# A change to a kernel

A Trainium2 kernel in raw Bass. Each change is traced through the code before it is run; then its result is given, and at the end why.

## The inputs

From the reference program:

~~~python
D_MODEL = 1024
BATCH = 1
SEQ = 256
DEPTH = 2
HEAD_DIM = 64
HEADS_PER_GROUP = 8
DILATION_GROUPS = ((128, 1), (512, 4), (2048, 16))
N_GROUPS = len(DILATION_GROUPS)
N_ATTN_HEADS = N_GROUPS * HEADS_PER_GROUP
QKV_WIDTH = N_ATTN_HEADS * HEAD_DIM
ATTN_OUT = HEADS_PER_GROUP * HEAD_DIM
CONV_WIDTH = D_MODEL
CONV_K = 3
D_FF = ((8 * D_MODEL // 3) + 127) // 128 * 128
IN_WIDTH = 3 * QKV_WIDTH + 3 * CONV_WIDTH + 2 * D_MODEL
NUM_BUCKETS = 32
MAX_DISTANCE = 2048
BLOCK = 128
N_SUB = 3
EPS = 1e-6
NEG_INF = -1e30
MLSTM_INNER = 2 * D_MODEL
MLSTM_HEADS = 4
MLSTM_HEAD_DIM = MLSTM_INNER // MLSTM_HEADS
MLSTM_CONV = 4
QKV_BLOCK = 4
MLSTM_CHUNK = 128
S5_GROUP = 16
S5_GROUPS = D_MODEL // S5_GROUP
S5_STATE = 64
S5_CHUNK = 128
DT_MIN = 0.001
DT_MAX = 0.1
D_FF_2 = 2816
N_EXPERTS = 8
TOP_K = 2
N_EVEN = (DEPTH + 1) // 2
N_ODD = DEPTH // 2
DEEPNORM_ALPHA = (2 * DEPTH) ** 0.25
DEEPNORM_BETA = (8 * DEPTH) ** -0.25
LN_EPS = 1e-5
_drawn_inputs = setup_inputs
def setup_inputs(seed=0):
    out = dict(first_inputs(seed))
    for name, value in second_inputs(seed + 1).items():
        if name != "x":
            out[name + "_2"] = value
    return out
def setup_inputs(seed=0):
    import zlib
    import numpy as np
    out = dict(_drawn_inputs(seed))
    spreads = {}
    factors = {'ada_b_2': 3.736,
     'ln_mix_g_2': 3.49,
     'ln_mix_b_2': 3.45,
     'ln_ffn_g_2': 3.708,
     'ln_ffn_b_2': 3.578,
     'mlstm_conv_b_2': 8.0,
     'mlstm_norm_w_2': 8.0,
     'mlstm_skip_2': 8.0,
     's5_lambda_re_2': 64.0,
     's5_lambda_im_2': 64.0,
     's5_b_re_2': 64.0,
     's5_b_im_2': 62.944,
     's5_c_re_2': 41.848,
     's5_c_im_2': 59.536,
     's5_log_dt_2': 60.096,
     's5_b_glu_2': 8.0}
    for name, (base, spread) in spreads.items():
        noise = np.random.default_rng([zlib.crc32(name.encode()), seed]).standard_normal(out[name].shape)
        drawn = base * np.exp(spread * noise) if base else spread * noise
        out[name] = __import__('jax').numpy.asarray(drawn.astype(out[name].dtype))
    for name, factor in factors.items():
        out[name] = (out[name] * factor).astype(out[name].dtype)
    return out
~~~

## The kernel

This version passes the check below. Parts that the changes do not touch are left out, as marked.

~~~python
from contextlib import ExitStack
import numpy as np
import concourse.bass as bass
from concourse import mybir
F32 = mybir.dt.float32
U32 = mybir.dt.uint32
I32 = mybir.dt.int32
ALU = mybir.AluOpType
ACT = mybir.ActivationFunctionType
AX = mybir.AxisListType.X
P = 128
D = 1024
S = 256
DEPTH = 2
DT = D // P
# ... lines 16 to 18 left out
HG = 8
NG = 3
# ... lines 21 to 25 left out
MT = 16
# ... lines 27 to 32 left out
YB = (5, 6, 4, 7)
# ... lines 34 to 44 left out
SLOTS = 3
WIDE = 2 * FT * P
BANKS = 8
LIN = 4
NARROW = 96
class Linear:
    def __init__(self, chunks, groups, width, source, adas=0, **also):
        self.chunks, self.groups, self.width, self.source = chunks, groups, width, source
        self.adas, self.also = adas, also
        self.full, self.free = [0] * LIN, [0] * LIN
        self.at = []
        for j in range(chunks):
            row = []
            for m in range(groups):
                b = (j * groups + m) % LIN
                row.append((b, self.full[b], self.free[b]))
                self.free[b] += 1
                if m < groups - 1:
                    self.full[b] += 1
            self.at.append(row)
            if j == SLOTS - 1:
                self.per_full, self.per_free = list(self.full), list(self.free)
        self.order = [(kind, n) for n in range(max(chunks, adas))
                      for kind, many in (("ada", adas), ("main", chunks)) if n < many]
        both = bool(chunks and adas)
        self.rounds = (min(chunks, adas) if both else max(chunks, adas)) // SLOTS
        self.step = 2 if both else 1
    def counts(self):
        c = {"chunk": self.chunks + self.adas, "of " + self.source: self.chunks, **self.also}
        for b in range(LIN):
            c[f"full{b}"] = self.full[b]
            c[f"free{b}"] = self.free[b]
        if self.adas:
            c["of ada"] = self.adas
        return c
class Rounds:
    def __init__(self, rounds, chunks, depth, source):
# ... lines 82 to 84 left out
        self.at, n = [], 0
        for groups in chunks:
# ... lines 87 to 94 left out
            self.at.append(row)
        self.groups = n
    def counts(self):
        c = {"chunk": self.rounds * SLOTS, "of " + self.source: self.rounds}
        for b in range(LIN):
            c[f"full{b}"] = self.rounds * self.per_full[b]
# ... lines 101 to 112 left out
def uses(**banks):
    c = {}
    for name, n in banks.items():
        c[f"full{name[1:]}"] = n
        c[f"free{name[1:]}"] = n
    return c
def with_(counts, **more):
    return {**counts, **more}
# ... lines 121 to 128 stand in the diff
        "load_x": with_(uses(b0=1, b1=1, b2=1, b3=1), cond_in=16, cond_set=1),
        "bias_rows": uses(b4=1),
        "ada0": Linear(0, 4, 32 * P, "none", adas=6),
    }
    layer = {
        "norm0": norm, "up0": up("up", 6), "down0": down("down"),
        "norm1": norm,
        "qk": Linear(6, 4, 32 * P, "w_qk", 6), "v": Linear(3, 4, 32 * P, "w_v"),
        "logits0": logits,
        "ccch": Linear(4, 4, 32 * P, "w_ccch"),
        "mix0": mix, "logits1": logits,
        "cb": Linear(2, 4, 32 * P, "w_cb"), "gate_a": Linear(2, 4, 32 * P, "w_gates"),
        "mix1": mix, "logits2": logits,
        "gate_b": Linear(2, 4, 32 * P, "w_gates"), "conv_out": Linear(2, 4, 32 * P, "w_conv_out"),
        "mix2": mix, "combine": with_(uses(b6=1, b7=1), shift=1, weights=1, mixed=1),
        "attn_out": Linear(1, 8, 32 * P, "w_attn_out", merged=1),
        "wo": Linear(2, 4, 32 * P, "w_o"), "cond": {"cond_in": 16, "cond_set": 1},
        "norm2": norm, "up2": up("up", 6), "down2": down("down"),
    }
    second = {
        "final_norm": with_(norm, h=0),
        "mod3": {"h": DT},
        "xm": Linear(4, 4, 32 * P, "m_xm", 3), "z": Linear(4, 4, 32 * P, "m_z", 3),
        "mconv": {"conv": MT, "xc": 1},
        "q": Linear(1, 16, 16 * P, "m_q"), "k": Linear(1, 16, 16 * P, "m_k"),
        "vT": Linear(1, 16, 16 * P, "m_v"), "vtok": Linear(1, 8, 16 * P, "m_v_again"),
        "gates": with_(uses(b4=1, b5=1), gate_logs=1, rows=1),
        "rows_t": with_(uses(b4=1, b5=1, b6=1), floor=1, decays=1),
# ... lines 157 to 170 stand in the diff
    expert = {
        "gather": with_(uses(b4=2, b5=3, b6=2, b7=2), picked=1),
# ... lines 173 to 179 stand in the diff
        self.stage, self.base, self.period = {}, {}, {}
        total = {}
        for part, times in stages():
            start, run = dict(total), dict(total)
            for name, what in part.items():
                self.stage[name] = what
                self.base[name] = dict(run)
                for k, n in (what.counts() if not isinstance(what, dict) else what).items():
# ... lines 188 to 195 left out
class Place:
    def __init__(self, plan, name, rep=0):
        self.name, self.what, self.rep = name, plan.stage[name], rep
        self.base, self.period = plan.base[name], plan.period[name]
    def of(self, signal, k=0, i=0, per=0):
        n = self.base.get(signal, 0) + k
        for reg, step in ((self.rep, self.period.get(signal, 0)), (i, per)):
            if isinstance(reg, int):
                n = n + reg * step
            elif step:
                n = reg * step + n
        return n
    def slot(self, pos, i=0, step=1):
        n = self.base.get("chunk", 0) + pos
        use = n // SLOTS
        for reg, per in ((self.rep, self.period["chunk"] // SLOTS), (i, step)):
            if isinstance(reg, int):
                use = use + reg * per
            elif per:
                use = reg * per + use
        return n % SLOTS, use
def walk(p, loop, main=None, ada=None):
    lin, do = p.what, {"main": main, "ada": ada}
# ... lines 219 to 234 left out
def at(i, step, k):
    return i * step + k if not isinstance(i, int) else i * step + k
# ... lines 237 to 240 left out
    def one(self):
        self.n += 1
        return 1
    def count(self, but=0):
        n = self.n - but
        for reg, step in self.rounds:
            n = reg * step + n
        return n
# ... lines 249 to 270 left out
def build(nc, dram, out, periods):
    plan = Plan()
    with ExitStack() as ctx:
        sb = lambda name, shape, dt=F32: ctx.enter_context(nc.sbuf_tensor(name, shape, dt))
        sem = lambda name: ctx.enter_context(nc.semaphore(name))
        psum = ctx.enter_context(nc.psum_tensor("psum", [P, BANKS * 512], F32))
        bank = lambda b: psum[:, b * 512:(b + 1) * 512]
        half = lambda b, k=0: psum[:, b * 512 + k * S:b * 512 + (k + 1) * S]
        ring = sb("ring", [P, SLOTS, WIDE])
        x = sb("x_t", [P, DT, S])
# ... lines 281 to 284 left out
        ones = sb("ones", [P, P])
# ... lines 286 to 290 left out
        mod1 = sb("mod1", [P, 6 * DT])
        gain = sb("gain", [P, DT])
        rms = sb("rms", [P, S])
# ... lines 294 to 302 left out
        count = sb("count", [1, NE], I32)
# ... lines 304 to 364 left out
        signal = {k: sem(k.replace(" ", "_")) for k in sorted(plan.total)
                  if k != "chunk" and not k.startswith("of ")}
        bank_free = [signal[f"free{b}"] for b in range(BANKS)]
        bank_full = [signal[f"full{b}"] for b in range(BANKS)]
        chunk_in = [sem(f"chunk_in{s}") for s in range(SLOTS)]
        chunk_done = [sem(f"chunk_done{s}") for s in range(SLOTS)]
        small_in = sem("small_in")
        ones_set = sem("ones_set")
        rows_out = sem("rows_out")
        table_out = sem("table_out")
        s5_in = sem("s5_in")
        route_in = sem("route_in")
        mgate_in = sem("mgate_in")
# ... lines 378 to 384 stand in the diff
        block = ctx.enter_context(nc.Block())
        def place(name, rep=0):
            return Place(plan, name, rep)
        def reads(p, b, k=0, i=0, per=0):
            return p.of(f"free{b}", k + 1, i, per)
        def products(p, b, k=0, i=0, per=0):
            return p.of(f"full{b}", k + 1, i, per)
        def last_ada(p):
            return p.slot(p.what.order.index(("ada", p.what.adas - 1)))
        def group_end(p, j, m, i, where):
            if m == p.what.groups - 1:
                return chunk_done[where[0]], where[1] + 2
            b, k, _ = p.what.at[j][m]
            return bank_full[b], products(p, b, k, i, 0 if isinstance(i, int) else p.what.per_full[b])
        def round_end(p, c, m, i, after=0):
            n, b, k, _ = p.what.at[c][m]
            if m == len(p.what.at[c]) - 1:
                slot, use = p.slot(c, i)
                return chunk_done[slot], use + after + 2
            return bank_full[b], products(p, b, k + after * p.what.per_full[b], i, p.what.per_full[b])
        @block.sync
        def _(sp):
            for dst, src in ((x_tok, dram["x"]), (ident[:, :], dram["ident"]), (vec[:, :], dram["vec"]),
# ... lines 408 to 411 left out
                sp.dma_start(dst, src).then_inc(small_in, 16)
            def stream(p):
                def load(source, width):
                    def chunk(n, i, where):
                        slot, use = where
                        src = dram[source][p.of("of " + source, n, i, SLOTS)]
                        sp.wait_ge(chunk_done[slot], use + 1)
                        sp.dma_start(ring[:, slot, 0:width], src).then_inc(chunk_in[slot], 16)
                    return chunk
                walk(p, loop_on(sp), load(p.what.source, p.what.width), load("ada", 32 * P))
            def stream_rounds(p):
                lin = p.what
                with sp.Fori(0, lin.rounds) as i:
                    src = dram[lin.source][p.of("of " + lin.source, 0, i, 1)]
                    for c, (lo, hi) in enumerate(zip(lin.edges, lin.edges[1:])):
                        slot, use = p.slot(c, i)
                        sp.wait_ge(chunk_done[slot], use + 1)
                        sp.dma_start(ring[:, slot, 0:hi - lo], src[:, lo:hi]).then_inc(chunk_in[slot], 16)
            def stream_sides(p):
                down = p.what
                for side in range(2):
                    src = dram[down.source][p.of("of " + down.source, side)]
                    for part, (lo, hi) in enumerate(zip(down.edges, down.edges[1:])):
                        slot, use = p.slot(side * down.parts + part)
                        sp.wait_ge(chunk_done[slot], use + 1)
                        sp.dma_start(ring[:, slot, 0:(hi - lo) * 512], src[:, lo * 512:hi * 512]).then_inc(chunk_in[slot], 16)
            for part, times in stages():
# ... lines 439 to 445 left out
                elif times > 1:
# ... lines 447 to 457 left out
        def _(pe):
# ... lines 459 to 463 left out
            def close(ins, p, j, m, slot):
                b = p.what.at[j][m][0]
                if m == p.what.groups - 1:
                    ins.then_inc(chunk_done[slot], 1)
                else:
                    ins.then_inc(signal[f"full{b}"], 1)
            def linear(p, moving, ready=None):
                lin = p.what
                depth = lin.width // P // lin.groups
                def chunk(j, i, where):
                    slot = chunk_landed(where)
                    for m in range(lin.groups):
                        b, _, k_free = lin.at[j][m]
                        pe.wait_ge(bank_free[b], reads(p, b, k_free, i, 0 if isinstance(i, int) else lin.per_free[b]))
                        for k in range(depth):
                            if ready and j == 0 and m == 0:
                                pe.wait_ge(signal["h"], ready.of("h", k + 1))
                            w = ring[:, slot, (m * depth + k) * P:(m * depth + k + 1) * P]
                            mm = pe.matmul(half(b), w, moving(k, j * lin.groups + m),
# ... lines 483 to 505 stand in the diff
                for k in range(DT):
                    pe.wait_ge(signal["squares"], p.of("squares", k + 1))
                    mm = pe.matmul(half(6), ones[:, :], h[:, k, :], start=(k == 0), stop=(k == DT - 1))
# ... lines 509 to 514 left out
            def v_product(p):
                for j in range(3):
                    slot = chunk_landed(p.slot(j))
                    for m in range(4):
                        b, _, k_free = p.what.at[j][m]
                        t, n = m // 2, m % 2
                        pe.wait_ge(bank_free[b], reads(p, b, k_free))
                        for k in range(DT):
                            mm = pe.matmul(half(b), h[:, k, t * P:(t + 1) * P],
# ... lines 524 to 526 left out
            def logits(p, g):
                for n in range(HG):
# ... lines 529 to 533 left out
                    pe.matmul(o[:, P:P + S], q[:, P:S], k, start=True, stop=True)\
                        .then_inc(signal[f"full{b}"], 1)
            def mix(p, g, lp):
                for n in range(HG):
# ... lines 538 to 543 left out
                    mm.then_inc(signal[f"full{b}"], 1)
# ... lines 545 to 559 left out
            def combine(p):
                pe.wait_ge(signal["mixed"], p.of("mixed", 1))
                for f in range(4):
# ... lines 563 to 568 left out
                    if f % 2:
                        mm.then_inc(signal[f"full{b}"], 1)
            pe.wait_ge(small_in, 128)
            p = place("load_x")
            for f in range(DT):
# ... lines 574 to 579 left out
                if f % 2:
                    mm.then_inc(signal[f"full{b}"], 1)
# ... lines 582 to 635 left out
            for t in range(TT):
                for k in range(3 * MT):
                    src = (mq, mk, mvt)[k // MT][:, k % MT, t * P:(t + 1) * P]
# ... lines 639 to 648 left out
            mm.then_inc(signal["full5"], 1)
# ... lines 650 to 658 left out
            for b in (5, 6):
# ... lines 660 to 663 left out
                mm.then_inc(signal[f"full{b}"], 1)
            p = place("scores")
            for n in range(MH):
# ... lines 667 to 671 left out
                mm.then_inc(signal[f"full{n}"], 1)
# ... lines 673 to 684 left out
            for n in range(MH):
                for t in range(TT):
# ... lines 687 to 691 left out
                    mm.then_inc(signal[f"full{b}"], 1)
            pe.wait_ge(signal["hn"], p.of("hn", 1))
            p = place("h_t")
            for f in range(MT):
# ... lines 696 to 701 left out
                if f % 2:
                    mm.then_inc(signal[f"full{b}"], 1)
# ... lines 704 to 781 left out
            pe.wait_ge(signal["h"], place("ln2").of("h", DT))
# ... lines 783 to 790 left out
            for t in range(TT):
                for f in range(DT):
# ... lines 793 to 796 left out
                    if f % 4 == 3:
                        mm.then_inc(signal[f"full{b}"], 1)
            p = place("router")
            pe.wait_ge(signal["gate"], p.of("gate", 1))
# ... lines 801 to 807 left out
            mm.then_inc(signal["full5"], 1)
# ... lines 809 to 888 left out
            pe.wait_ge(signal["h"], place("ln3").of("h", DT))
            for t in range(TT):
                for f in range(DT):
# ... lines 892 to 895 left out
                    if f % 4 == 3:
                        mm.then_inc(signal[f"full{b}"], 1)
        @block.scalar
        def _(act):
            steps = Steps(act, periods["act"])
            def evacuate(p, mine, do):
                lin = p.what
                def chunk(j, i, where):
                    for m in mine:
                        b, _, k = lin.at[j][m]
                        act.wait_ge(*group_end(p, j, m, i, where))
                        do(j, m, i, half(b)).then_inc(bank_free[b], 1)
                walk(p, loop_on(act), chunk)
            def gated(p, func, buf, bias_col=None):
                lin = p.what
                def chunk(j, i, where):
                    for m in (0, 2):
# ... lines 913 to 915 left out
                        act.activation(buf[:, m // 2, :], half(b), func).then_inc(bank_free[b], 1)
                walk(p, loop_on(act), chunk)
            def root(p, b):
                act.wait_ge(bank_free[b], reads(p, b, 0) + 1)
                act.activation(rms[:, :], rms[:, :], ACT.Sqrt).then_inc(signal["root"], 1)
            def norm(p):
                for k in range(DT):
                    act.wait_ge(bank_free[k % LIN], reads(p, k % LIN, k // LIN - 1))
                    act.activation(h[:, k, :], x[:, k, :], ACT.Square).then_inc(signal["squares"], 1)
                root(p, 5)
            def layer_norm(p):
                for k in range(DT):
                    act.wait_ge(signal["mean"], p.of("mean", k + 1))
                    act.activation(h[:, k, :], x[:, k, :], ACT.Square).then_inc(signal["squares"], 1)
# ... lines 930 to 952 left out
            for b in range(LIN):
                act.wait_ge(bank_free[b], reads(place("norm0", 0), b))
# ... lines 955 to 1007 left out
            act.activation(row(2), row(2), ACT.Exp, scale=-1.0).then_inc(act_done, steps.one())
# ... lines 1009 to 1012 left out
            act.activation(small[:, 32:40], small[:, 24:32], ACT.Exp, scale=-1.0).then_inc(signal["floor"], 1)
            act.wait_ge(bank_free[6], reads(p, 6, 0) + 1)
            act.activation(decay[:, :, :], decay[:, :, :], ACT.Exp, scale=-1.0).then_inc(signal["decays"], 1)
# ... lines 1016 to 1026 left out
            act.activation(turns_s, turns_s, ACT.Sin, scale=SIN_SCALE).then_inc(act_done, steps.one())
            act.activation(turns_c, turns_c, ACT.Sin, scale=SIN_SCALE).then_inc(signal["s5_trig"], 1)
# ... lines 1029 to 1032 left out
            act.activation(sin_s5, turn, ACT.Sin, scale=SIN_SCALE).then_inc(act_done, steps.one())
            act.wait_ge(act_done, steps.count())
            act.activation(cos_s5, cos_s5, ACT.Sin, bias=quarter, scale=-SIN_SCALE).then_inc(act_done, steps.one())
# ... lines 1036 to 1038 left out
            def inputs_in(g):
# ... lines 1040 to 1046 left out
                if g % 4 == 3:
                    act.sem_inc(chunk_in[slot], 16)
# ... lines 1049 to 1054 left out
            for half_of in range(2):
                f = slice(4 * half_of, 4 * half_of + 4)
                act.wait_ge(signal["h"], place("ln1").of("h", 4 * half_of + 4))
# ... lines 1058 to 1074 left out
            act.sem_inc(signal["k_set"], 1)
            for q in range(4):
                act.wait_ge(bank_full[YB[q]], products(p, YB[q]))
                for part in range(4):
                    for i in range(SB):
                        src = bank(YB[q])[32 * i:32 * i + 32, :].rearrange("p (f q b) -> p f q b", f=2, q=4)[:, :, part, :]
# ... lines 1081 to 1084 left out
                act.sem_inc(signal["gelu"], 1)
# ... lines 1086 to 1102 left out
            for e in steps.loop("expert", NE):
                p = place("gather", e)
                for f in range(0, DT, 2):
                    b = LIN + f % LIN
                    act.wait_ge(bank_full[b], products(p, b, f // LIN))
                    act.activation(h[:, f, :], half(b), ACT.Copy).then_inc(bank_free[b], 1)
                p = place("upE", e)
                lin = p.what
                with act.Fori(0, lin.rounds // 2) as i:
                    for c, members in enumerate(lin.at):
                        for m, (n, b, _, k) in enumerate(members):
                            act.wait_ge(*round_end(p, c, m, i))
                            act.activation(mid[:, at(i, lin.groups, n), :], half(b), ACT.Silu).then_inc(bank_free[b], 1)
                p = place("downE", e)
                for side in range(2):
                    slot, use = p.slot((side + 1) * p.what.parts - 1)
# ... lines 1119 to 1121 left out
            layer_norm(place("ln3"))
            p = place("store")
# ... lines 1124 to 1128 left out
        def _(dve):
# ... lines 1130 to 1145 left out
            def ada_next(p, col, bias_cols):
                n = 4 * p.what.adas
# ... lines 1148 to 1152 left out
            def evacuate(p, mine, do, sums=None):
                lin = p.what
                def chunk(j, i, where):
                    for m in mine:
                        dve.wait_ge(*group_end(p, j, m, i, where))
                        do(j, m, i, half(lin.at[j][m][0])).then_inc(bank_free[lin.at[j][m][0]], 1)
                walk(p, loop(p), chunk, sums)
            def gated(p, buf, dst, sums=None):
                lin = p.what
                def chunk(j, i, where):
                    for m in (1, 3):
                        b, _, k = lin.at[j][m]
                        dve.wait_ge(*group_end(p, j, m, i, where))
                        dve.wait_ge(bank_free[b - 1], reads(p, b - 1, lin.at[j][m - 1][2], i, 0 if isinstance(i, int) else lin.per_free[b - 1]) + 1)
# ... lines 1167 to 1177 stand in the diff
            def scale_x():
                dve.tensor_scalar(x[:, :, :], x[:, :, :], ALPHA, None, ALU.mult).then_inc(dve_done, steps.one())
                dve.wait_ge(dve_done, steps.count())
            def mean_square(p, b, eps):
                dve.wait_ge(bank_full[b], products(p, b))
                dve.tensor_scalar(rms[:, :], half(b), 1.0 / D, eps, ALU.mult, ALU.add).then_inc(bank_free[b], 1)
                dve.wait_ge(signal["root"], p.of("root", 1))
                dve.reciprocal(rms[:, :], rms[:, :]).then_inc(dve_done, steps.one())
                dve.wait_ge(dve_done, steps.count())
            def norm(p, dst, gains):
                mean_square(p, 5, EPS)
                for k in range(DT):
                    dve.scalar_tensor_tensor(dst[:, k, :], x[:, k, :], gains[:, k:k + 1], rms[:, :],
                                             ALU.mult, ALU.mult).then_inc(dve_done, steps.one())
                dve.wait_ge(dve_done, steps.count())
            def norm_mod(p):
                mean_square(p, 5, EPS)
                for k in range(DT + 1):
                    if k < DT:
                        dve.scalar_tensor_tensor(h[:, k, :], x[:, k, :], gain[:, k:k + 1], rms[:, :],
# ... lines 1198 to 1201 left out
            def modulate(shift, scale):
                for k in range(DT):
                    dve.tensor_scalar(h[:, k, :], x[:, k, :], mod1[:, scale + k:scale + k + 1],
# ... lines 1205 to 1215 left out
            def take_second(p, a, z):
# ... lines 1217 to 1219 left out
                dve.tensor_scalar(mod1[:, a:z], mod_next[:, a:z], 1.0, None, ALU.add).then_inc(dve_done, steps.one())
# ... lines 1221 to 1224 left out
            def layer_norm(p, g, b):
                dve.wait_ge(bank_full[5], products(p, 5))
                dve.tensor_scalar(rms[:, :], half(5), 1.0 / D, None, ALU.mult).then_inc(bank_free[5], 1)
                dve.wait_ge(bank_free[5], reads(p, 5, 0) + 1)
                for k in range(DT):
                    dve.tensor_tensor(x[:, k, :], x[:, k, :], rms[:, :], ALU.subtract).then_inc(signal["mean"], 1)
# ... lines 1231 to 1317 left out
            dve.tensor_tensor(bias_row[:, 0:383], psum[0:NG * HG, 4 * 512:4 * 512 + 383], off_mask,
                              ALU.add).then_inc(bank_free[4], 1)
            dve.wait_ge(rows_out, 16)
            p = place("ada0")
# ... lines 1322 to 1327 stand in the diff
                    dve.wait_ge(bank_free[b], reads(on("norm0"), b))
                dve.tensor_copy(lvec[:, 0:3 * DT], vec[:, bass.ds(l * (3 * DT) + VEC["norm_g"], 3 * DT)]).then_inc(dve_done, steps.one())
                dve.tensor_copy(lvec[:, 3 * DT:6 * DT],
                                vec[:, bass.ds(l * (3 * DT) + VEC["conv_w"], 3 * DT)]).then_inc(dve_done, steps.one())
                dve.wait_ge(dve_done, steps.count())
                gate = mod[:, 2 * DT:3 * DT]
                take_first(on("norm0"), 0, True)
# ... lines 1335 to 1341 stand in the diff
                         dve.tensor_copy(qk[:, at(i, 12, 4 * j + m), :], ps), ada_sums(on("qk")))
                ada_next(on("qk"), 0, ada_b(2, l))
                evacuate(on("v"), (1, 3), lambda j, m, i, ps:
# ... lines 1345 to 1359 left out
                for m in range(DT):
                    b = p.what.at[0][m][0]
                    dve.wait_ge(*group_end(p, 0, m, 0, p.slot(0)))
                    dve.tensor_tensor(sig_a[:, m, :], sig_a[:, m, :], half(b), ALU.mult).then_inc(bank_free[b], 1)
# ... lines 1364 to 1376 stand in the diff
            modulate(0, DT)
            rest = VEC["ada_b_2"] + 3 * DT
            evacuate(place("xm"), (1, 3), lambda j, m, i, ps:
                     dve.tensor_copy(xm[:, at(i, 12, 4 * j + m), :], ps), ada_sums(place("xm")))
# ... lines 1381 to 1421 left out
            one_row = ones[0:MH, 0:1].to_broadcast([MH, S])
# ... lines 1423 to 1499 left out
            for f in range(MT):
# ... lines 1501 to 1503 left out
                e = dve.scalar_tensor_tensor(mh[:, f, :], half(b, f % 2), vcol("mlstm_norm_w_2", f),
# ... lines 1505 to 1508 left out
                    e.then_inc(dve_done, steps.one())
            for b in range(LIN):
                dve.wait_ge(bank_free[b], reads(place("m_out"), b))
# ... lines 1512 to 1518 stand in the diff
            ada_next(place("up3"), 0, vcol("ada_b_2", 6 * DT, 6 * DT))
            scale_x()
            p = place("s5_b")
# ... lines 1522 to 1570 left out
            for src, rounded, dst in ((25, 26, 25), (4, 5, 2), (6, 10, 3)):
                dve.tensor_scalar(s(rounded), s(src), 1.0, ROUND, ALU.mult, ALU.add).then_inc(dve_done, steps.one())
# ... lines 1573 to 1575 left out
                e = dve.tensor_tensor(s(dst), s(src), s(rounded), ALU.subtract)
# ... lines 1577 to 1606 left out
            later_outputs(0)
            later_outputs(1)
            down = place("down3")
# ... lines 1610 to 1615 stand in the diff
                if f in (0, 1):
                    later_outputs(2 + f)
                elif f in (2, 3, 4):
                    earlier_inputs(f - 2)
                    if f == 4:
                        dve.sem_inc(signal["s5_consts"], 1)
                elif f == 5:
# ... lines 1623 to 1630 left out
            take_second(place("ln1"), 0, 6 * DT)
            layer_norm(place("ln1"), vcol("ln_ffn_g_2", 0, DT), vcol("ln_ffn_b_2", 0, DT))
            sp5 = place("s5")
            for half_of in range(2):
                for k in range(4 * half_of, 4 * half_of + 4):
                    dve.tensor_scalar(h[:, k, :], x[:, k, :], mod1[:, DT + k:DT + k + 1], mod[:, k:k + 1],
                                      ALU.mult, ALU.add).then_inc(signal["h"], 1)
                f = slice(4 * half_of, 4 * half_of + 4)
                dve.wait_ge(signal["h"], place("ln1").of("h", 4 * half_of + 4))
# ... lines 1640 to 1647 left out
            for q in range(4):
# ... lines 1649 to 1667 left out
                for src, dst in ((pr[0], z_r), (pr[2], z_i)):
                    dve.tensor_tensor_scan(dst, mag, src.rearrange("p n b -> p (n b)"), 0.0, ALU.mult, ALU.add)\
# ... lines 1670 to 1683 left out
            p = place("glu")
            for j in range(4):
                for m in (0, 2):
                    b, _, k = p.what.at[j][m]
                    f = 2 * j + m // 2
                    dve.wait_ge(*group_end(p, j, m, 0, p.slot(j)))
                    dve.wait_ge(bank_free[b + 1], reads(p, b + 1, p.what.at[j][m + 1][2]) + 1)
                    dve.scalar_tensor_tensor(y_t[:, f, :], half(b), vcol("s5_b_glu_2", f),
                                             val2[:, m // 2, :], ALU.add, ALU.mult).then_inc(bank_free[b], 1)
            for b in range(LIN):
# ... lines 1694 to 1702 stand in the diff
            lg = small[:, 80:96].rearrange("p (t n) -> p t n", t=TT)
            top = small[:, 96:112].rearrange("p (t n) -> p t n", t=TT)
            idx = small[:, 112:128].rearrange("p (t n) -> p t n", t=TT)
            gate = small[:, 64:80].rearrange("p (t n) -> p t n", t=TT)
# ... lines 1707 to 1725 left out
            for t in range(TT):
                dve.tensor_scalar(gate[:, t, :], iota8[:, :], idx[:, t, 0:1], small[:, 132 + t:133 + t],
# ... lines 1728 to 1731 left out
            dve.tensor_tensor(gate, gate, gate2, ALU.add).then_inc(dve_done, steps.one())
# ... lines 1733 to 1736 left out
            for t in range(TT):
                e = dve.scalar_tensor_tensor(chosen[:, t * NE:(t + 1) * NE], iota8[:, :], idx[:, t, 0:1], gate2[:, t, :],
                                             ALU.is_equal, ALU.add)
                if t == TT - 1:
                    e.then_inc(signal["gate"], 1)
# ... lines 1742 to 1745 left out
            dve.tensor_tensor_scan(ranks_t, ones[0:NE, 0:1].to_broadcast([NE, S]), chosen_t, 0.0,
                                   ALU.mult, ALU.add).then_inc(dve_done, steps.one())
            dve.wait_ge(dve_done, steps.count())
            dve.tensor_tensor(rms[0:NE, :], ranks_t, chosen_t, ALU.mult).then_inc(bank_free[5], 1)
# ... lines 1750 to 1757 left out
            dve.tensor_copy(listed[:, 0:NE, TT:2 * TT], gate.rearrange("p t e -> p e t")).then_inc(dve_done, steps.one())
# ... lines 1759 to 1776 left out
            for e in steps.loop("expert", NE):
                p = place("gather", e)
                for f in range(1, DT, 2):
                    b = LIN + f % LIN
                    dve.wait_ge(bank_full[b], products(p, b, f // LIN))
                    dve.tensor_copy(h[:, f, :], half(b)).then_inc(bank_free[b], 1)
# ... lines 1783 to 1785 left out
                lin = p.what
                for i in steps.loop("upE rounds", lin.rounds // 2):
                    for c, members in enumerate(lin.at):
                        for m, (n, b, _, k) in enumerate(members):
                            dve.wait_ge(*round_end(p, c, m, i, lin.rounds // 2))
                            o = mid[:, at(i, lin.groups, n), :]
                            dve.tensor_tensor(o, o, half(b), ALU.mult).then_inc(bank_free[b], 1)
                pick(at(e, 1, 1))
                p = place("downE", e)
                for side in range(2):
                    slot, use = p.slot((side + 1) * p.what.parts - 1)
# ... lines 1797 to 1799 left out
                for f in range(DT):
                    b = LIN + f % LIN
                    dve.wait_ge(bank_full[b], products(p, b, f // LIN))
                    dve.tensor_tensor(acc[:, f, :], acc[:, f, :], half(b), ALU.add).then_inc(bank_free[b], 1)
            for b in range(LIN, BANKS):
# ... lines 1805 to 1813 stand in the diff
                dve.wait_ge(bank_full[b], products(p, b))
                dve.tensor_copy(y_tok[:, b // 2, (b % 2) * 512:(b % 2 + 1) * 512], bank(b))\
                    .then_inc(y_set_dve, 1)
        @block.gpsimd
        def _(pool):
            steps = Steps(pool, periods["pool"])
            for b in range(BANKS):
                pool.sem_inc(signal[f"free{b}"], 1)
            for s in range(SLOTS):
                pool.sem_inc(chunk_done[s], 1)
            def load_cond(row):
                src = bass.AP(dram["cond"].tensor, row * D, [[0, P], [1, D]])
                pool.dma_start(cond[:, :], src).then_inc(signal["cond_in"], 16)
            load_cond(0)
            pool.memset(ones[:, :], 1.0).then_inc(ones_set, 1)
# ... lines 1829 to 1831 left out
            src = bass.AP(dram["bias_rows"].tensor, P - 1, [[383, NG * HG], [-1, P], [1, S]])
            pool.dma_start(dram["bias_table"], src).then_inc(table_out, 16)
            pool.wait_ge(table_out, 16)
            for l in range(DEPTH):
                for g in range(NG):
# ... lines 1837 to 1841 left out
                    else:
                        for b in range(LIN):
                            pool.wait_ge(bank_free[b], reads(place("norm1", l), b))
                    src = dram["bias_table"][g * HG:(g + 1) * HG].rearrange("h i j -> i h j")
                    pool.dma_start(bias[:, :, :], src).then_inc(signal["bias_in"], 16)
# ... lines 1847 to 1853 left out
            for b in range(LIN):
                pool.wait_ge(bank_free[b], reads(place("ln0"), b))
# ... lines 1856 to 1915 left out
        "steps": np.tile(np.arange(1, NB + 1, dtype=np.float32), (P, 1)),
# ... lines 1917 to 1946 left out
        "m_out": by_tile(a["mlstm_w_out_2"][0], 2),
# ... lines 1948 to 1962 left out
def program(nc, arrays, periods):
    dram = {}
    for name, a in arrays.items():
        dram[name] = nc.dram_tensor(f"in_{name}_dram", a.shape, mybir.dt.from_np(a.dtype),
                                    kind="ExternalInput").ap()
    dram["m_v_again"] = dram["m_v"]
    dram["bias_rows"] = nc.dram_tensor("bias_rows_dram", (NG * HG, 383), F32, kind="Internal").ap()
    dram["bias_table"] = nc.dram_tensor("bias_table_dram", (NG * HG, P, S), F32, kind="Internal").ap()
# ... lines 1971 to 1982 left out
~~~

## The check

Each version is built for the chip and then run in the instruction-level simulator with its race detector on. The run must end, and the outputs must be finite and agree with the reference within bounds. A version can fail by a data race, a semaphore race, a deadlock, NaN or inf, wrong values, a read of memory that it has not written, or a refusal by the build. The simulator fills memory that was never written with NaN and refuses most reads of bytes that still belong to an earlier tile.

## Change 1, to the kernel above

~~~diff
--- before.py
+++ after.py
@@ -121,8 +121,10 @@
 def stages():
     up = lambda src, adas=0: Linear(11, 4, 32 * P, src, adas)
     down = lambda src: Linear(4, 2, 44 * P, src)
-    norm = with_(uses(b5=1), squares=DT, root=1, h=DT)
+    norm = with_(uses(b5=1), squares=DT, most_squares=1, root=1, h=DT)
     ln = with_(uses(b5=1, b6=1), mean=DT, squares=DT, root=1, h=DT)
+    ln_after = with_(ln, most_x=1)
+    ln_along = with_(ln, x_summed=DT)
     logits = with_(uses(b4=4, b5=4), maxima=1, probs=HG, bias_in=16)
     mix = uses(b4=4, b5=4, b6=1, b7=1)
     prologue = {
@@ -157,14 +159,14 @@
         "scores": uses(b0=1, b1=1, b2=1, b3=1),
         "numer": with_(uses(b0=2, b1=2, b2=2, b3=2, b7=1), mvar=1, mroot=1, hn=1),
         "h_t": with_(uses(b0=2, b1=2, b2=2, b3=2), mh=1),
-        "m_out": Linear(4, 2, 32 * P, "m_out"), "ln0": ln,
+        "m_out": Linear(4, 2, 32 * P, "m_out"), "ln0": ln_after,
         "up3": up("up_3", 12), "down3": down("down_3"),
         "s5_b": {"s5_dt": 1, "s5_turns": 1, "s5_trig": 1, "s5_consts": 1, "s5_tables": 1, "s5_waves": 1},
-        "ln1": ln,
+        "ln1": ln_after,
         "s5_v": Made(2),
         "s5_k": with_(uses(b4=1, b7=1), k_zero=1, k_set=1),
         "s5": with_(uses(b0=2, b4=1, b5=1, b6=1, b7=1), free2=2, us_act=16, us_dve=16, states=4, gelu=4),
-        "glu": Linear(4, 4, 32 * P, "glu"), "ln2": ln,
+        "glu": Linear(4, 4, 32 * P, "glu"), "ln2": ln_along,
         "router": with_(uses(b4=2, b5=1), top=1, ratio=1, gate=1, picked=1),
         "tokens": uses(b0=1, b1=1, b2=1, b3=1),
     }
@@ -173,7 +175,7 @@
         "upE": Rounds(4, (4, 4, 3), DT, "up_e"), "downE": Sides((0, 8, 15, 22), "down_e"),
         "scatter": uses(b4=2, b5=2, b6=2, b7=2),
     }
-    epilogue = {"ln3": ln, "store": uses(b0=1, b1=1, b2=1, b3=1)}
+    epilogue = {"ln3": ln_along, "store": uses(b0=1, b1=1, b2=1, b3=1)}
     return [(prologue, 1), (layer, DEPTH), (second, 1), (expert, NE), (epilogue, 1)]
 class Plan:
     def __init__(self):
@@ -378,7 +380,6 @@
         y_set_act = sem("y_set_act")
         y_set_dve = sem("y_set_dve")
         stored = sem("stored")
-        x_summed = sem("x_summed")
         act_done = sem("act_done")
         dve_done = sem("dve_done")
         pool_done = sem("pool_done")
@@ -483,23 +484,29 @@
                                            start=(k == 0), stop=(k == depth - 1))
                         close(mm, p, j, m, slot)
                 walk(p, loop, chunk)
-            def over_features(b, src):
-                for k in range(DT):
-                    mm = pe.matmul(half(b), ones[:, :], src[:, k, :], start=(k == 0), stop=(k == DT - 1))
-                mm.then_inc(signal[f"full{b}"], 1)
             def norm(p):
                 pe.wait_ge(bank_free[5], reads(p, 5))
-                for k in range(DT):
-                    pe.wait_ge(signal["squares"], p.of("squares", k + 1))
-                    mm = pe.matmul(half(5), ones[:, :], h[:, k, :], start=(k == 0), stop=(k == DT - 1))
-                mm.then_inc(signal["full5"], 1)
+                pe.wait_ge(signal["most_squares"], p.of("most_squares", 1))
+                pe.matmul(half(5), ones[:, :], h[:, 0, :], start=True, stop=False)
+                pe.wait_ge(signal["squares"], p.of("squares", DT))
+                pe.matmul(half(5), ones[:, :], h[:, DT - 1, :], start=False, stop=True).then_inc(signal["full5"], 1)
+            def mean(p):
+                pe.wait_ge(bank_free[5], reads(p, 5))
+                if "most_x" in p.what:
+                    pe.wait_ge(signal["most_x"], p.of("most_x", 1))
+                    pe.matmul(half(5), ones[:, :], rms[:, :], start=True, stop=False)
+                    for b in range(LIN):
+                        pe.wait_ge(bank_free[b], reads(p, b))
+                    pe.matmul(half(5), ones[:, :], x[:, DT - 1, :], start=False, stop=True).then_inc(signal["full5"], 1)
+                else:
+                    for b in range(LIN):
+                        pe.wait_ge(bank_free[b], reads(p, b))
+                    for k in range(DT):
+                        pe.wait_ge(signal["x_summed"], p.of("x_summed", k + 1))
+                        mm = pe.matmul(half(5), ones[:, :], x[:, k, :], start=(k == 0), stop=(k == DT - 1))
+                    mm.then_inc(signal["full5"], 1)
             def layer_norm(p, between=None):
-                for b in range(LIN):
-                    pe.wait_ge(bank_free[b], reads(p, b))
-                if p.name in ("ln2", "ln3"):
-                    pe.wait_ge(x_summed, 1 if p.name == "ln2" else 2)
-                pe.wait_ge(bank_free[5], reads(p, 5))
-                over_features(5, x)
+                mean(p)
                 if between:
                     between()
                 pe.wait_ge(bank_free[6], reads(p, 6))
@@ -1167,11 +1174,32 @@
                         o = dst[:, at(i, 6, 2 * j + m // 2), :]
                         dve.tensor_tensor(o, buf[:, m // 2, :], half(b), ALU.mult).then_inc(bank_free[b], 1)
                 walk(p, loop(p), chunk, sums)
-            def add_to_x(p, scale):
+            def squares_so_far(p, f):
+                dve.wait_ge(signal["squares"], p.of("squares", f + 1))
+                e = dve.tensor_tensor(h[:, 0, :], h[:, 0, :], h[:, f, :], ALU.add)
+                if f == DT - 2:
+                    e.then_inc(signal["most_squares"], 1)
+                else:
+                    e.then_inc(dve_done, steps.one())
+                    dve.wait_ge(dve_done, steps.count())
+            def x_so_far(p, f):
+                e = dve.tensor_tensor(rms[:, :], x[:, 0, :] if f == 1 else rms[:, :], x[:, f, :], ALU.add)
+                if f == DT - 2:
+                    e.then_inc(signal["most_x"], 1)
+                else:
+                    e.then_inc(dve_done, steps.one())
+                    dve.wait_ge(dve_done, steps.count())
+            def add_to_x(p, scale, after):
                 lin = p.what
                 for j in range(lin.chunks):
                     for m in range(lin.groups):
                         f, b = j * lin.groups + m, lin.at[j][m][0]
+                        if f > 1 and "most_squares" in after.what:
+                            squares_so_far(after, f - 1)
+                        elif f > 1:
+                            for k in range(LIN):
+                                dve.wait_ge(bank_free[k], reads(after, k) - 2 + (k < f) + (k + 4 < f))
+                            x_so_far(after, f - 1)
                         dve.wait_ge(*group_end(p, j, m, 0, p.slot(j)))
                         dve.scalar_tensor_tensor(x[:, f, :], half(b), scale[:, f:f + 1], x[:, f, :],
                                                  ALU.mult, ALU.add).then_inc(bank_free[b], 1)
@@ -1322,6 +1350,8 @@
             dve.wait_ge(signal["cond_set"], p.of("cond_set", 0))
             walk(p, loop(p), None, ada_sums(p))
             ada_next(p, 0, ada_b(0))
+            for f in range(1, DT - 1):
+                squares_so_far(place("norm0", 0), f)
             for l in steps.loop("layer", DEPTH):
                 on = lambda name: place(name, l)
                 for b in range(LIN):
@@ -1335,7 +1365,7 @@
                 norm_mod(on("norm0"))
                 gated(on("up0"), act2, mid, ada_sums(on("up0")))
                 ada_next(on("up0"), 0, ada_b(1, l))
-                add_to_x(on("down0"), gate)
+                add_to_x(on("down0"), gate, on("norm1"))
                 take_first(on("norm1"), 1, False)
                 norm_mod(on("norm1"))
                 evacuate(on("qk"), (1, 3), lambda j, m, i, ps:
@@ -1364,13 +1394,13 @@
                 for b in range(LIN):
                     dve.wait_ge(bank_free[b], reads(on("wo"), b))
                 dve.tensor_tensor(merged[:, :, :], merged[:, :, :], sig_a[:, :, :], ALU.add).then_inc(signal["merged"], 1)
-                add_to_x(on("wo"), gate)
+                add_to_x(on("wo"), gate, on("norm2"))
                 dve.wait_ge(signal["cond_set"], on("cond").of("cond_set", 1))
                 take_first(on("norm2"), 2, True)
                 norm_mod(on("norm2"))
                 gated(on("up2"), act2, mid, ada_sums(on("up2")))
                 ada_next(on("up2"), 0, ada_b(3, l))
-                add_to_x(on("down2"), gate)
+                add_to_x(on("down2"), gate, place("norm0", at(l, 1, 1)))
             p = place("final_norm")
             norm(p, x, vcol("final_g", 0, DT))
             take_second(place("mod3"), 0, 3 * DT)
@@ -1512,7 +1542,7 @@
             dve.tensor_tensor(mh[:, :, :], mh[:, :, :], zs[:, :, :], ALU.mult).then_inc(signal["mh"], 1)
             take_second(place("m_out"), 3 * DT, 6 * DT)
             scale_x()
-            add_to_x(place("m_out"), mod1[:, 2 * DT:3 * DT])
+            add_to_x(place("m_out"), mod1[:, 2 * DT:3 * DT], place("ln0"))
             layer_norm(place("ln0"), vcol("ln_mix_g_2", 0, DT), vcol("ln_mix_b_2", 0, DT))
             modulate(3 * DT, 4 * DT)
             gated(place("up3"), act2, mid, ada_sums(place("up3")))
@@ -1610,6 +1640,10 @@
             for f in range(DT):
                 j, m = f // 2, f % 2
                 b = down.what.at[j][m][0]
+                if f > 1:
+                    for k in range(LIN):
+                        dve.wait_ge(bank_free[k], reads(place("ln1"), k) - 2 + (k < f) + (k + 4 < f))
+                    x_so_far(place("ln1"), f - 1)
                 dve.wait_ge(*group_end(down, j, m, 0, down.slot(j)))
                 dve.scalar_tensor_tensor(x[:, f, :], half(b), mod1[:, 5 * DT + f:5 * DT + f + 1], x[:, f, :],
                                          ALU.mult, ALU.add).then_inc(bank_free[b], 1)
@@ -1694,9 +1728,7 @@
                 dve.wait_ge(bank_free[b], reads(place("ln2"), b))
             for f in range(DT):
                 dve.scalar_tensor_tensor(x[:, f, :], y_t[:, f, :], mod1[:, 2 * DT + f:2 * DT + f + 1],
-                                         x[:, f, :], ALU.mult, ALU.add).then_inc(dve_done, steps.one())
-            dve.wait_ge(dve_done, steps.count())
-            dve.sem_inc(x_summed, 1)
+                                         x[:, f, :], ALU.mult, ALU.add).then_inc(signal["x_summed"], 1)
             layer_norm(place("ln2"), vcol("ln_mix_g_2", DT, DT), vcol("ln_mix_b_2", DT, DT))
             modulate(3 * DT, 4 * DT)
             p = place("router")
@@ -1805,9 +1837,7 @@
                 dve.wait_ge(bank_free[b], reads(place("ln3"), b))
             for f in range(DT):
                 dve.scalar_tensor_tensor(x[:, f, :], acc[:, f, :], mod1[:, 5 * DT + f:5 * DT + f + 1],
-                                         x[:, f, :], ALU.mult, ALU.add).then_inc(dve_done, steps.one())
-            dve.wait_ge(dve_done, steps.count())
-            dve.sem_inc(x_summed, 1)
+                                         x[:, f, :], ALU.mult, ALU.add).then_inc(signal["x_summed"], 1)
             layer_norm(place("ln3"), vcol("ln_ffn_g_2", DT, DT), vcol("ln_ffn_b_2", DT, DT))
             p = place("store")
             for b in (0, 2):
~~~

### Trace

1. The diff in order.
 - `stages()`: `norm` gains `most_squares=1`; `ln0` and `ln1` use `ln_after` (`most_x=1`); `ln2` and `ln3` use `ln_along` (`x_summed=DT`).
 - The plain semaphore `x_summed` goes.
 - PE: `over_features` goes. `norm` becomes two matmuls into bank 5, on `h[:, 0, :]` and `h[:, 7, :]`. `mean` is new.
 - DVE: `squares_so_far` adds into `h[:, 0, :]`, `x_so_far` adds into `rms`, and `add_to_x` takes `after`.
 - DVE: six calls of `squares_so_far` come before the layer loop.
 - Four callers of `add_to_x` pass a stage, and the `down3` loop gains `x_so_far`.
 - The adds before `ln2` and `ln3` increment `signal["x_summed"]` each.

2. Names and plan counts. `signal` is built from `plan.total`, so `most_squares`, `most_x` and `x_summed` exist. All three norms of a layer use `norm`, giving a layer period of 3 for `most_squares`. `final_norm` is `with_(norm, h=0)` and keeps the key. `x_summed` has base 0 at `ln2` and base 8 at `ln3`; PE waits for 1..8 and then 9..16, and DVE increments eight times at each. The semaphore count grows by two minus one. Counts match.

3. Which square does each DVE add read? ACT's `norm` waits `reads(p, k % LIN, k // LIN - 1)`. For `norm1`, `down0` frees every bank twice. With B the count before `down0`, k=0..3 wait for B+1 and k=4..7 for B+2. At loop f=2 DVE calls `squares_so_far(after, 1)` and waits for `squares` base+2, which covers h0 and h1. At f=5 it waits base+5, and at f=7 base+7. ACT increments `squares` in queue order, and the Trainium skill's ScalarE queue is strict FIFO, so the value names the squares already written.

4. Can that circle? Before add 7, DVE needs square k=6, which needs bank 2 freed twice, by adds 2 and 6. Both were issued earlier. Before add 2 it needs k=1, hence bank 1 freed once, by add 1. PE's down product waits only on bank frees, all from earlier adds. For `wo`, two chunks of four groups also give b = f % 4. No cycle appears in the printed lines. One part is hidden: ACT's order of the `cond` refresh relative to `norm2` and the pool wait behind it. The printed lines give no dependence of that refresh on the last `wo` adds.

5. In-place accumulation. `h[:, 0, :]` is read and written by successive DVE instructions. The page on VectorE warns that its drain does not make a read after write safe. For f=1..5 each add increments `dve_done` and is followed by `dve.wait_ge(dve_done, steps.count())`, so the f=6 add reads a finished value. It increments `most_squares`, on which PE waits before the first matmul. The sum there is squares 0..6; PE then waits `squares` 8 and adds h7. All eight enter once.

6. Who next overwrites h0? `norm_mod` writes it after `mean_square` waits `bank_full[5]`. That increment sits on the second matmul; matmuls complete in program order by the Trainium skill, so the h0 read is over. The DVE write of f=6 is also ordered, through `most_squares`, PE and `full5`. ACT's next square of h0 belongs to a later norm. The earlier ACT write to h0 precedes DVE's through `squares`.

7. First and last trips of the layer loop. Before the loop, DVE calls `squares_so_far(place("norm0", 0), f)` for f=1..6, making one `most_squares`. ACT's squares for layer 0 follow its own waits on the `load_x` frees and need nothing DVE does after these calls. In the loop, `down2` passes `place("norm0", at(l, 1, 1))`. For l=0 this is base+3 of `most_squares`, that is layer 1's `norm0`. For l=1 it is base+6; `final_norm` is first in the next part, so its base is also 6. DVE makes 1+3+3=7 increments, and the plan has 3·2+1=7. The register form `(l*1+1)*step+n` matches the existing `pick(at(e, 1, 1))` style.

8. Mean sum for `ln0`. `reads(after, k)` counts `m_out`'s two frees per bank, so minus 2 is the level before the first add. Loop f=2: banks 0 and 1 get +1, adds 0 and 1 finished. Loop f=5: bank 0 gets +2, banks 1..3 get +1, adds 0..4 finished. Loop f=7: banks 0..2 get +2, bank 3 gets +1, so x6 is finished. The increments come from DVE's own earlier adds, so no wait hangs. `scale_x()` ends with its own wait, so the summed x is scaled.

9. `rms` as accumulator. The f=1 call writes x0+x1 without reading `rms`, so no old value enters. Calls 2..6 add x2..x6, with `dve_done` waits between them; the last increments `most_x`. PE multiplies by `rms`, waits for all four banks, then multiplies by x7. `layer_norm` on DVE overwrites `rms` only after `full5`. The ACT square root uses it later still.

10. Does something disturb `rms` during `down3`? Between adds stand `later_outputs(2 + f)` and `earlier_inputs(f - 2)`, whose bodies are left out; whether they use `rms` is not shown. The printed scratch there is named `s(...)`. For `ln1` no stage between it and `down3` uses banks 0..3, so the arithmetic of step 8 holds.

11. `ln2` and `ln3`: removed is the `dve_done` wait after the eight adds. The next DVE access to x is the subtraction, after `bank_full[5]`; the matmul on x7 incremented it after PE waited for `x_summed` base+8. The order is carried. The adds no longer use `steps.one()`, so the step count needs none. PE's waits on the four banks stay in the else branch.

12. Bank 5: `mean` and `norm` both wait `reads(p, 5)` first, and the group stays open across the second wait with no other matmul between. `start` is set only on the first, which resets the accumulation bits. Operands are fp32 `[128, 256]` in SBUF, legal on VectorE and PE; both inputs of each new DVE add start at partition 0.

13. Numerics: seven squares or values are added per partition in fp32 before the ones product, which only regroups the same sum. No new inf or NaN source arises.

14. Weighing: no certain fault follows. The riskiest new access is the shared reuse of `h[:, 0, :]`, closed by `pe.wait_ge(signal["most_squares"], ...)` and the `full5` wait; next is `rms` across the hidden S5 helpers. The forecast is that the version passes, with the residual risk in those hidden lines.

Verdict before the run: it passes the check (chance of passing: 85 in 100).

### Result

The version passed the check. It also gave the right result on a Trainium2 chip.

## Why change 1 passed

A near version failed with a data race:

~~~text
RaceCondition: Single-core race (core 0)
READ(x_t) without proper synchronization with prior op WRITE(x_t) which is DVE instruction #1054, but this READ is only synchronized with DVE instructions through #1053.
Prior Instruction I-9546 : DVE TensorScalarPtr wait:S[full0]>=131 out=[dt.float32@x_t_set:[[2048, 128], [1, 256]]] in=[dt.float32@psum_set:[[4096, 128], [1, 256]], dt.float32@mod1_set+16:[[48, 128], [1, 1]], dt.float32@x_t_set:[[2048, 128], [1, 256]]] op0=AluOpType.mult reverse0=False op1=AluOpType.add reverse1=False apply_transpose=False is_tensor_scalar_addr=False is_scalar_tensor_tensor=True is_tensor_tensor_scan=False negate_second_output=False  update:S[free0]++1
[cut]
~~~

From that version to this one:

~~~diff
--- before.py
+++ after.py
@@ -1199,5 +1199,5 @@
                         elif f > 1:
                             for k in range(LIN):
-                                dve.wait_ge(bank_free[k], reads(after, k) - 2 + (4 + k < f))
+                                dve.wait_ge(bank_free[k], reads(after, k) - 2 + (k < f) + (k + 4 < f))
                             x_so_far(after, f - 1)
                         dve.wait_ge(*group_end(p, j, m, 0, p.slot(j)))
@@ -1643,5 +1643,5 @@
                 if f > 1:
                     for k in range(LIN):
-                        dve.wait_ge(bank_free[k], reads(place("ln1"), k) - 2 + (4 + k < f))
+                        dve.wait_ge(bank_free[k], reads(place("ln1"), k) - 2 + (k < f) + (k + 4 < f))
                     x_so_far(place("ln1"), f - 1)
                 dve.wait_ge(*group_end(down, j, m, 0, down.slot(j)))
~~~

The easiest place to break is `x_so_far`, which reads columns of `x` that earlier adds on the same VectorE queue have just written. The Trainium skill's VectorE page says queue order and the per-op drain do not make such a read safe, so the read needs a wait that covers the write, or an explicit drain.

Here the wait is `dve.wait_ge(bank_free[k], reads(after, k) - 2 + (k < f) + (k + 4 < f))`, since each add increments its bank's `free`. `m_out` frees each bank twice and bank is f % 4. At f=2 banks 0 and 1 must be one above the starting level, so adds 0 and 1 are finished. At f=5 bank 0 must be two above and banks 1 to 3 one, covering adds 0 to 4. At f=7 banks 0 to 2 must be two above and bank 3 one, covering adds 0 to 6.

The near version had `(4 + k < f)` alone. At f=2 that is 0 for every bank, a level reached before any add. Its message names the write I-9546: bank 0, `mod1_set+16`, update `S[free0]++1`, which is add f=0 of `m_out`. The reader's text is cut; likely it is the f=1 call, which reads `x[:, 0, :]` and `x[:, 1, :]`. The `down3` loop differs in the same way; its failure alone was not run.

The trace in hindsight. Step 8 decided it, counting the bank levels at f=2, 5 and 7. Step 9 covers the `rms` chain.

Step 2 is false: "grows by two minus one". `signal` gains three names (`most_squares`, `most_x`, `x_summed`) and one plain semaphore goes, so the net is two more.

Step 4 is false: "waits only on bank frees". `linear` also calls `chunk_landed(where)`, whose body is left out.

Step 14 ranked `h[:, 0, :]` as riskiest; the near version's race was in the reads of `x` that step 8 closes.

Steps 4, 7 and 10 rested partly on left-out lines. The pass settles for the simulator the doubts over the `cond` refresh and over `rms` across `later_outputs` and `earlier_inputs`; the chip's right result is separate evidence.

To carry over. When a running sum is interleaved with the VectorE adds that produce its inputs, work out for each trip which adds each semaphore level proves finished, starting with the first trip, because same-engine order does not cover the read.
